# A change to a kernel

A Trainium2 kernel in raw Bass. Each change is traced through the code before it is run; then its result is given, and at the end why.

## The inputs

From the reference program:

~~~python
D_MODEL = 1024
BATCH = 1
SEQ = 512
DEPTH = 1
ATTN_HEADS = 8
HEAD_DIM = 64
ATTN_WIDTH = ATTN_HEADS * HEAD_DIM
CONV_GROUPS = 8
CONV_CH = D_MODEL - ATTN_WIDTH
MIX_WIDTH = ATTN_WIDTH + CONV_CH
IN_COLS = 3 * ATTN_WIDTH + 2 * CONV_CH
CONV_KERNEL = 31
MOBA_BLOCK = 256
MOBA_TOPK = 3
Q_CHUNK = 128
NUM_BUCKETS = 32
MAX_DISTANCE = 128
D_FF = -(-8 * D_MODEL // (3 * 256)) * 256
RMS_EPS = 1e-6
LN_EPS = 1e-5
NEG_INF = -1e30
ATTN_SCALE = HEAD_DIM ** -0.5
DEPTH_2 = 2
ROT_DIM = HEAD_DIM // 4
ROPE_THETA = 500000.0
Q_BLOCK = 128
EPS = 1e-6
FOX_HEADS = D_MODEL // (2 * HEAD_DIM)
FOX_WIDTH = FOX_HEADS * HEAD_DIM
FOX_FGATE_BIAS = 3.0
DIFF_V_DIM = 2 * HEAD_DIM
DIFF_HEADS = D_MODEL // (2 * DIFF_V_DIM)
DIFF_WIDTH = DIFF_HEADS * DIFF_V_DIM
DSA_HEADS = D_MODEL // (2 * HEAD_DIM)
DSA_NOPE = HEAD_DIM - ROT_DIM
DSA_WIDTH = DSA_HEADS * HEAD_DIM
DSA_KV_RANK = 128
IDX_HEADS = 4
IDX_DIM = 64
IDX_TOPK_MAX = 256
SB_HEADS = D_MODEL // (2 * HEAD_DIM)
D_FF_2 = 2816
def setup_inputs(seed=0):
    out = dict(first_inputs(seed))
    for name, value in second_inputs(seed + 1).items():
        if name != "x":
            out[name + "_2"] = value
    return out
def setup_inputs(seed=0):
    import zlib
    import numpy as np
    out = dict(_drawn_inputs(seed))
    spreads = {}
    factors = {'mix_norm_g': 3.44,
     'conv_ln_g': 2.782,
     'ffn_norm_g': 3.068,
     'ffn_norm_2': 2.965,
     'final_norm_2': 8.077,
     'ev_fgate_b_2': 26.624,
     'ev_subln_2': 4.281,
     'od_kv_norm_2': 8.0,
     'ffn_conv_b_2': 2.908}
    for name, (base, spread) in spreads.items():
        noise = np.random.default_rng([zlib.crc32(name.encode()), seed]).standard_normal(out[name].shape)
        drawn = base * np.exp(spread * noise) if base else spread * noise
        out[name] = __import__('jax').numpy.asarray(drawn.astype(out[name].dtype))
    for name, factor in factors.items():
        out[name] = (out[name] * factor).astype(out[name].dtype)
    return out
~~~

## The kernel

This version passes the check below. Parts that the changes do not touch are left out, as marked.

~~~python
from contextlib import ExitStack
import math
import numpy as np
import concourse.bass as bass
from concourse import mybir
F32 = mybir.dt.float32
F32R = mybir.dt.float32r
BF16 = mybir.dt.bfloat16
I32 = mybir.dt.int32
ALU = mybir.AluOpType
ACT = mybir.ActivationFunctionType
AX = mybir.AxisListType
P = 128
S = 512
D = 1024
DC = D // P
HD = 64
# ... lines 18 to 27 left out
SCALE = HD ** -0.5
# ... lines 29 to 43 left out
    _o += 4 if _name.startswith("down") else _k
NSLAB = _n
DOWN_K = (8, 8, 6)
COL = {}
# ... lines 48 to 54 stand in the diff
NCOL = _c
FILLS = [("norm0", 8, 8), ("att1", 8, 4), ("norm1", 8, 8), ("norm3", 8, 8), ("att2", 8, 4),
         ("norm4", 8, 8), ("norm5", 8, 8), ("att3", 8, 0), ("norm6", 8, 8)]
FILL, LOWS = {}, {}
# ... lines 59 to 69 left out
QKV = {"in1": 0, "in2": 6, "in3": 19}
# ... lines 71 to 118 left out
SEMS = (
    "consts", "add0", "pos_in", "bias_in", "rows_out", "bias_out", "fg_out", "nc_in",
    "whi", "wlo", "slab",
    "sq", "sums", "root", "rstd", "u",
    "ahi", "alo", "x",
    "gains", "sq3", "acc", "acc2", "acc3", "afree", "r23_act", "r23_dve", "rtok_mm", "rtok", "evg", "ev",
# ... lines 125 to 131 stand in the diff
    "sc", "taken", "ex", "rc", "pr", "tr", "pt", "pv", "v_shift", "dv",
    "df_e2", "df_sq", "df_sum", "df_ln", "df_root", "oev",
)
def build(nc, weights, vectors, x_in, positions, bias_rows, buckets, uk, uv,
          squares, ramp, out):
    ctx = ExitStack()
    decay_dram = nc.dram_tensor("decay_rows_scratch", (HEADS, S), F32, kind="Internal").ap()
    rows_dram = nc.dram_tensor("bias_rows_scratch", (HEADS, 640), F32, kind="Internal").ap()
    with ctx:
        def sb(name, shape, dt=F32):
            return ctx.enter_context(nc.sbuf_tensor(name, shape, dt))
        sb("to_kilobyte", [P, 224])
        xT = sb("xT", [P, DC, S])
        a_hi = sb("a_hi", [P, DC, S], F32R)
        a_lo = sb("a_lo", [P, DC, S], F32R)
        raw = sb("raw", [P, 2, 2048])
        w_hi = sb("w_hi", [P, 2, 2048], F32R)
        w_lo = sb("w_lo", [P, 2, 2048], F32R)
        tmp = sb("tmp", [P, 6, S])
# ... lines 151 to 163 stand in the diff
        def area(*wanted):
            with ExitStack() as here:
                return [here.enter_context(nc.sbuf_tensor(n, s, d)) for n, s, d in wanted]
# ... lines 167 to 173 left out
        ring2, pT2, qk2, v2, ncb, cq_t = area(
# ... lines 175 to 177 left out
        ring3, pT3, qk3, v3, ckv, v4, wuk, wuv, iwq, score, selm, max8 = area(
# ... lines 179 to 184 left out
        RING = {1: ring1, 2: ring2, 3: ring3}
        PT = {1: pT1, 2: pT2, 3: pT3}
        QK = {1: qk1, 2: qk2, 3: qk3}
# ... lines 188 to 193 stand in the diff
        def lane_rows(lane):
            return slice(HD * lane, HD * lane + HD)
        def lane_ring(u, lane):
            return RING[u.t][:, (2 * u.n + lane) % 8, 0:u.w]
        def lane_scores(u, lane):
            pair = 0 if shared(u) else u.n % 2
            return ps[:, 2 * pair + lane, 0:u.w]
        def shared(u):
            return u.t == 2 and u.n < ALONE or u.t == 3 and u.n < ALONE3
        def evicted(run, i):
# ... lines 204 to 206 left out
            return u if u is not None and u.last and u.kind != "diff" else None
        def lanes_of(u):
            return (0,) if u.kind == "diff" else (0, 1)
        sem = {name: ctx.enter_context(nc.semaphore("s_" + name)) for name in SEMS}
# ... lines 211 to 213 left out
        block = ctx.enter_context(nc.Block())
        def ready_x(k, c):
            return DC * (k - 1) + c + 1
# ... lines 217 to 223 stand in the diff
                sp.dma_start(raw[:, n, :], weights[n]).then_inc(landed[n], 16)
            with sp.Fori(0, NSLAB // 2 - 1) as i:
                for j in range(2):
                    sp.wait_ge(sem["wlo"], i * 2 + (j + 1))
                    sp.dma_start(raw[:, j, :], weights[i * 2 + (j + 2)]).then_inc(landed[j], 16)
            for c in range(DC):
                sp.wait_ge(sem["x"], DC * UPDATE["norm7"] + c + 1)
                sp.dma_start(out[c], xT[:, c, :]).then_inc(s_out, 16)
            sp.wait_ge(s_out, 16 * DC)
        @block.gpsimd
        def _(pool):
            def wait(name, value):
                pool.wait_ge(sem[name], value)
# ... lines 237 to 255 left out
            for c in range(1, 6):
                for squares_in, first, total, name in (("sq", 0, 3, "acc2"), ("sq3", 2, 5, "acc3")):
# ... lines 258 to 261 left out
                    nc.gpsimd.tensor_tensor(tmp[:, total, :], tmp[:, first if c == 1 else total, :],
                                            tmp[:, first + step * (c % 2), :], ALU.add).then_inc(sem[name], 1)
            wait("fg_dve", 4)
            pool.dma_start(decay_dram, fg[:, 2, :]).then_inc(sem["fg_out"], 16)
            wait("fg_out", 16)
            for h in range(HEADS):
                row = bass.AP(tensor=decay_dram.tensor, offset=h * S, ap=[[0, P], [1, S]])
                pool.dma_start(ncb[:, h, :], row).then_inc(sem["nc_in"], 16)
            wait("nc_in", 16 * HEADS)
            wait("cq_ev", 1)
            for u in runs_of(2)[1]:
# ... lines 273 to 275 left out
                for lane in range(2):
                    h = 2 * u.p + lane
                    nc.gpsimd.tensor_scalar(tmp[:, a + lane, 0:u.w], ncb[:, h, 0:u.w],
                                            cq_t[:, u.qt, h:h + 1], None, ALU.add).then_inc(sem["age"], 1)
                wait("age", 2 * u.m + 2)
                own = tmp[:, a:a + 2, u.w - P:u.w]
                nc.gpsimd.tensor_tensor(own, own, tri_b.unsqueeze(1).to_broadcast([P, 2, P]), ALU.add
                                        ).then_inc(sem["dec"], 1)
# ... lines 284 to 288 left out
            wait("qkv", QKV["in3"] + 9)
# ... lines 290 to 293 left out
        def _(pe):
            def wait(name, value):
                pe.wait_ge(sem[name], value)
# ... lines 297 to 334 left out
            def late_sum(k):
                wait("acc", 7 * LATE[k] + 7)
                pe.matmul(ps[:, BT, :], ones, tmp[:, 3, :], start=True, stop=True).then_inc(sem["sums"], 1)
# ... lines 338 to 381 left out
            def token_rows(roots):
                for t in range(QT):
                    m = pe.transpose(ps[:, 6, t * P:(t + 1) * P], roots[:, t * P:(t + 1) * P], ident)
                m.then_inc(sem["rtok_mm"], 1)
            def ffn_down(name, f, k):
# ... lines 387 to 398 left out
                    if p and k == 7:
                        norm_sum(k, 2 * p - 2)
                        norm_sum(k, 2 * p - 1)
# ... lines 402 to 412 stand in the diff
                    wait("taken", 2 * u.n)
                elif u.n >= 2:
                    wait("taken", 2 * (u.n - 1))
                if u.kind == "diff" and u.first:
                    wait("rope", 5 + u.p)
                if u.kind == "fox" and u.first and u.p % 2 == 0:
                    wait("qkv", QKV["in2"] + (9 if u.p == 0 else 12))
                if u.t == 2 and u.n == ALONE:
                    wait("qkv", QKV["in2"] + 13)
                if u.t == 1 and u.n < 2:
                    wait("qkv", 5 + u.n)
                if u.kind == "sb" and u.m == 0:
                    wait("qkv", QKV["in3"] + 10)
                if u.n == ALONE3:
                    wait("qkv", QKV["in3"] + 11)
                if u.kind == "dsa" and u.m == 0:
                    wait("rope", 16)
                for lane in range(2):
# ... lines 431 to 433 left out
                    else:
                        c = 8 if u.kind in ("diff", "sb") else 0
                        qq, kk = QK[u.t][f, c + u.p, q], QK[u.t][f, c + 4 + u.p, 0:u.w]
                    m = pe.matmul(lane_scores(u, lane), qq, kk, start=True, stop=u.kind != "sb")
                    if u.kind != "sb":
                        m.then_inc(sem["sc"], 1)
                if u.kind == "sb":
                    for lane in range(2):
                        pe.matmul(lane_scores(u, lane)[:, u.w - P:u.w], ident_b[:, :], causal[:, 385:513],
                                  start=False, stop=True).then_inc(sem["sc"], 1)
# ... lines 444 to 451 stand in the diff
                    if u.kind == "fox" and u.m == 3 and lane:
                        wait("df_ln", DIFFH)
                    e = lane_ring(u, lane)
                    for b in range(u.qt + 1):
                        m = pe.transpose(ps[:, BT + lane, b * P:(b + 1) * P], e[:, b * P:(b + 1) * P], ident)
                    m.then_inc(sem["tr"], 2 if diff else 1)
            def values(u):
                wait("pt", 2 * u.n + 2)
                if u.first and u.group >= 2:
                    wait("oev", u.group - 1)
                if u.t == 2 and u.first and u.p % 2 == 0:
                    j = {"diff": (6, 7), "fox": (10, 13)}[u.kind][u.p // 2]
                    wait("qkv", QKV["in2"] + j)
                if u.kind == "diff" and u.m == 0:
                    wait("rtok", 1)
                    wait("cq_ev", 1)
                if u.kind == "sb" and u.m == 0:
# ... lines 469 to 485 left out
            def expand_values(t):
                if t == 0:
                    pe.wait_ge(sem["l3_in"], 32)
                    wait("kv_dve", 2)
                    wait("lg_relu", 12)
# ... lines 491 to 501 left out
            def filler(name, j, step):
                n = BASE[name] + j
                if step == 0:
                    wait("wlo", n + 1)
                    wait("qkv", QKV[name] + (j if name == "in2" else j - 1))
# ... lines 507 to 538 left out
            pe.wait_ge(sem["consts"], 32)
            wait("add0", DC - 1)
            pe.matmul(ps[:, BT, :], ones, tmp[:, 3, :], start=True, stop=True).then_inc(sem["sums"], 1)
# ... lines 542 to 567 left out
            pe.matmul(ps[:, 6, 0:2], sq_f[0:HD, 0, :], small[0:HD, 0:2], start=True,
# ... lines 569 to 574 left out
            for bank, tiles in ((BT, (3, 0, 1)), (BT + 1, (5, 2, 4))):
                for k, part in enumerate(tiles):
                    pe.matmul(ps[:, bank, :], ones, tmp[:, part, :], start=k == 0, stop=k == 2
                              ).then_inc(sem["sums"], 1)
            for j in range(1, 6):
                project("in2", j, tokens=j >= 5)
                if j == 4:
                    wait("r23_dve", 2)
                    wait("lam_act", 1)
                    token_rows(r23)
                    wait("fg_dve", 4)
                    for t in range(QT):
# ... lines 587 to 596 stand in the diff
            ffn_down("down2", 1, 5)
            def latent():
                wait("kv_sq", 1)
                wait("rtok", 2)
                pe.matmul(ps[:, 6, :], ones, tmp[:, 2, :], start=True, stop=True).then_inc(sem["kv_sum"], 1)
            def index_logits(b):
                for h in range(IDXH):
                    g = (QT - 1 - b) * IDXH + h
                    if g >= IDXH:
                        wait("lg_relu", g - IDXH + 1)
                    elif h == IDXH - 1:
                        wait("kv_root", 1)
                    f = slice(HD * (h % 2), HD * (h % 2) + HD)
# ... lines 610 to 613 left out
            project("in3", 1)
            wait("rstd", ROOT[5])
            token_rows(tmp[:, 5, :])
            wait("qkv", QKV["in3"] + 1)
# ... lines 618 to 629 stand in the diff
            wait("iw_ev", 1)
            index_logits(3)
            project("in3", 4)
            index_logits(2)
# ... lines 634 to 647 stand in the diff
            expand_keys(0)
            expand_keys(1)
            project("in3", 9)
# ... lines 651 to 657 left out
        def _(act):
            A = nc.scalar
            def wait(name, value):
                act.wait_ge(sem[name], value)
# ... lines 662 to 680 left out
            def root(k):
# ... lines 682 to 685 left out
                A.activation(tmp[:, 5, :], tmp[:, 4, :], ACT.Exp, scale=-0.5).then_inc(sem["rstd"], 1)
# ... lines 687 to 729 left out
            def roots_twice():
# ... lines 731 to 734 left out
                A.activation(tmp[:, 0, :], tmp[:, 4, :], ACT.Exp, scale=-0.5).then_inc(sem["r23_act"], 1)
                A.activation(tmp[:, 1, :], tmp[:, 4, :], ACT.Exp, scale=-1.0).then_inc(sem["r23_act"], 1)
# ... lines 737 to 740 left out
                A.activation(tmp[:, 1, :], tmp[:, 4, :], ACT.Exp, scale=-0.5).then_inc(sem["r23_act"], 1)
# ... lines 742 to 765 left out
            def ffn_conv(name, f):
                cols = COL["ffn2" if f == 1 else "ffn3"]
                with act.Fori(0, FC // 2) as i:
                    act.preload_act_table_set("silu_and_others")
                    for j in range(2):
# ... lines 771 to 774 left out
                        for g in (1, 0):
# ... lines 776 to 783 left out
                            A.activation(tmp[:, 3 + j if g else 2, :], tmp[:, g, :], ACT.Identity,
                                         bias=b, scale=w).then_inc(sem["lin"], 1)
# ... lines 786 to 789 left out
            def exps(u):
                for lane in range(2):
                    slot = (2 * u.n + lane) % 8
                    wait("taken", 2 * u.n + lane + 1)
                    e = lane_ring(u, lane)
                    A.activation(e, e, ACT.Exp, bias=stat[:, slot, 0:1], scale=-1.0,
                                 accum_out=stat[:, slot, 1:2]).then_inc(sem["ex"], 1)
            def sticks(u):
                if u.n >= 4:
                    wait("tr", 2 * (u.n - 4) + 2)
                for lane in range(2):
                    wait("sc", 2 * u.n + lane + 1)
                    A.activation(lane_ring(u, lane), lane_scores(u, lane), ACT.Sigmoid, scale=-1.0
                                 ).then_inc(sem["taken"], 1)
            def move(u):
                if u.n >= 2:
                    wait("pv", u.n - 1)
                if u.kind == "sb" and u.m == 0:
                    wait("dv", 5)
                for lane in lanes_of(u):
                    diff = u.kind == "diff"
# ... lines 811 to 816 stand in the diff
                n, kind = len(run), run[0].kind
                ends = {i: u for i, u in enumerate(run) if u.last}
                for i in range(-AHEAD, n + 6):
                    a = i + AHEAD
                    if a < n:
                        if run[a].kind == "sb":
# ... lines 823 to 827 left out
                    norms = {k: ends[i - k] for k in (2, 4) if i - k in ends and ends[i - k].kind == "diff"}
                    if 4 in norms:
                        u = norms[4]
                        wait("df_sum", u.p + 1)
                        A.activation(tmp[:, 0, :], ps[:, BT + 1, :], ACT.Ln, bias=col("eps"),
                                     scale=1.0 / P).then_inc(sem["df_ln"], 1)
# ... lines 834 to 851 left out
                    if 4 in norms:
                        u = norms[4]
                        wait("df_ln", u.p + 1)
                        A.activation(tmp[:, 0, :], tmp[:, 0, :], ACT.Exp, scale=-0.5).then_inc(sem["df_root"], 1)
# ... lines 856 to 864 left out
            act.wait_ge(sem["consts"], 32)
            split(0)
            root(0)
# ... lines 868 to 874 stand in the diff
                         ).then_inc(sem["rope_act"], 1)
            for j in range(10):
                n, o = BASE["in1"] + j, PAIR["in1"] + j
                if j < 4:
                    wait("slab", n + 1)
                    if j == 0:
                        wait("rope_act", 3)
# ... lines 882 to 886 left out
                if j >= 4:
                    wait("slab", n + 1)
                    bank = ps[:, 2 * (o % 2):2 * (o % 2) + 2, :]
                    if j < 8:
                        A.activation(qk1[:, 2 * (j - 4):2 * (j - 4) + 2, :], bank, ACT.Copy,
                                     scale=SCALE if j < 6 else 1.0).then_inc(sem["qkv"], 1)
                    else:
                        A.copy(v1[:, :, 256 * (j - 8):256 * (j - 7)], bank.rearrange(
                            "p b (t c) -> p (b t) c", c=256)).then_inc(sem["qkv"], 1)
# ... lines 896 to 904 left out
            A.activation(tmp[:, 5, :], tmp[:, 4, :], ACT.Exp, scale=-0.5).then_inc(sem["ln_act"], 1)
            for c in range(4):
                wait("ln_dve", 5 + c)
                A.activation(tmp[:, c, :], cacc[:, c, :], ACT.Silu, bias=col("ln_b", c),
                             scale=col("ln_g", c)).then_inc(sem["ln_act"], 1)
# ... lines 910 to 917 left out
            for j in range(6):
                split(BASE["in2"] + j + 2)
                if j == 0:
                    wait("fg_dve", 1)
                    A.activation(fg[:, 1, :], fg[:, 0, :], ACT.Abs).then_inc(sem["fg_act"], 1)
                    wait("fg_act", 1)
                    A.activation(fg[:, 1, :], fg[:, 1, :], ACT.Exp, scale=-1.0).then_inc(sem["fg_act"], 1)
# ... lines 925 to 930 stand in the diff
            late_down("down2", 5)
            root(5)
# ... lines 933 to 938 stand in the diff
                    wait("qkv", QKV["in3"] + 3)
                    A.activation(tmp[:, 2, :], ckv[:, :], ACT.Square).then_inc(sem["kv_sq"], 1)
                if j == 3:
                    wait("kv_sum", 1)
                    A.activation(tmp[:, 4, :], ps[:, 6, :], ACT.Ln, bias=col("eps"), scale=1.0 / RANK
                                 ).then_inc(sem["kv_root"], 1)
                    wait("kv_root", 1)
                    A.activation(tmp[:, 3, :], tmp[:, 4, :], ACT.Exp, scale=-0.5).then_inc(sem["kv_root"], 1)
                if 3 <= j < 6:
                    b = 6 - j
                    for h in range(IDXH):
# ... lines 950 to 955 left out
                        A.activation(tmp[:, LOGIT_TILE[h], 0:P * (b + 1)], ps[:, LOGIT_BANK[h], 0:P * (b + 1)],
                                     ACT.Relu).then_inc(sem["lg_relu"], 1)
# ... lines 958 to 967 left out
        def _(dve):
            Vv = nc.vector
            def wait(name, value):
                dve.wait_ge(sem[name], value)
# ... lines 972 to 981 left out
            def normed(k, name):
                split(0)
                wait("rstd", ROOT[k])
                for c in range(DC + 1):
                    if c < DC:
                        if c >= 2:
                            wait("alo", LOWS[name] + c - 1)
                        Vv.scalar_tensor_tensor(out=tmp[:, 2 + c % 2, :], in0=xT[:, c, :],
                                                scalar=col("gain", DC * k + c), in1=tmp[:, 5, :],
                                                op0=ALU.mult, op1=ALU.mult).then_inc(sem["u"], 1)
                    if c:
                        low(c - 1, tmp[:, 2 + (c - 1) % 2, :], FILL[name] + c)
            def normed_residual(k):
                wait("rstd", ROOT[k])
                for c in range(DC):
                    Vv.scalar_tensor_tensor(out=xT[:, c, :], in0=xT[:, c, :],
                                            scalar=col("gain", DC * k + c), in1=tmp[:, 5, :],
                                            op0=ALU.mult, op1=ALU.mult).then_inc(sem["x"], 1)
# ... lines 1000 to 1077 left out
            def ffn_conv(name, f):
                cols = COL["ffn2" if f == 1 else "ffn3"]
                with dve.Fori(0, FC // 2) as i:
                    for j in range(2):
# ... lines 1082 to 1090 left out
                        for tap in (1, 0):
                            for g in (1, 0):
# ... lines 1093 to 1098 left out
                                to = tmp[:, 3 + j if g else 2, lag:S]
# ... lines 1100 to 1115 left out
            def taps(count):
                for _ in range(count):
# ... lines 1118 to 1122 left out
                    if j == 0:
                        wait("glu", c + 1)
                        Vv.tensor_scalar(cacc[:, c, :], src, col("conv_w", c * TAPS), col("conv_b", c),
                                         ALU.mult, ALU.add).then_inc(sem["taps"], 1)
                    else:
                        wait("taps", latest[c])
                        Vv.scalar_tensor_tensor(out=cacc[:, c, :], in0=src, scalar=col("conv_w", c * TAPS + j),
                                                in1=cacc[:, c, :], op0=ALU.mult, op1=ALU.add
# ... lines 1131 to 1133 left out
            def move_features(name, j, dst, scale, halves=2, pair=None):
                n, o = BASE[name] + j, PAIR[name] + j
                wait("slab", n + 1)
                bank = 2 * (o % 2 if pair is None else pair)
                rows = (r23[:, :] if name == "in2" else tmp[:, 5, :]).unsqueeze(1).to_broadcast([P, halves, S])
                Vv.scalar_tensor_tensor(out=dst, in0=ps[:, bank:bank + halves, :], scalar=scale, in1=rows,
                                        op0=ALU.mult, op1=ALU.mult).then_inc(sem["qkv"], 1)
            def move_tokens(name, j, v, c0, pair=None):
                n, o = BASE[name] + j, PAIR[name] + j
                wait("slab", n + 1)
                bank = 2 * (o % 2 if pair is None else pair)
                Vv.tensor_tensor(v[:, :, c0:c0 + 256], ps[:, bank:bank + 2, :].rearrange(
                    "p b (t c) -> p (b t) c", c=256), small[:, 8:12].unsqueeze(2).to_broadcast([P, QT, 256]),
# ... lines 1147 to 1155 stand in the diff
                Vv.tensor_tensor(x, x, sc, ALU.add).then_inc(sem["rope"], 1)
            def taken(u):
                if u.n >= 4:
                    wait("tr", 2 * (u.n - 4) + 2)
                if u.kind == "diff" and u.m == 3:
                    wait("rope", 8)
                for lane in range(2):
                    h = 2 * u.p + lane
                    slot = (2 * u.n + lane) % 8
                    dst, src = lane_ring(u, lane), lane_scores(u, lane)
                    wait("sc", 2 * u.n + lane + 1)
                    if u.kind == "moba":
                        mask = bias_t[:, h, 0:u.w][:, ::-1]
                    elif u.kind == "fox":
                        wait("dec", u.m + 1)
                        mask = tmp[:, 2 + (2 * u.m + lane) % 4, 0:u.w]
                    elif u.kind == "diff":
# ... lines 1173 to 1176 left out
                    Vv.tensor_tensor_reduce(out=dst, in0=src, in1=mask, scale=-1.0, scalar=3e38, op0=ALU.add,
                                            op1=ALU.min, accum_out=stat[:, slot, 0:1]).then_inc(sem["taken"], 1)
            def sb_left(u):
                for lane in range(2):
                    wait("taken", 2 * u.n + lane + 1)
                    back = lane_ring(u, lane)[:, ::-1]
                    Vv.tensor_tensor_scan(back, back, back, 1.0, ALU.mult, ALU.bypass).then_inc(sem["pr"], 1)
            def factors(u):
# ... lines 1185 to 1188 left out
                if u.kind != "diff":
                    for lane in range(2):
                        e = lane_ring(u, lane)
                        Vv.tensor_scalar(e, e, stat[:, a + lane, 2:3], None, ALU.mult).then_inc(sem["pr"], 1)
# ... lines 1193 to 1206 left out
            def attend(run, spare=lambda i: None, filled={}):
# ... lines 1208 to 1210 left out
                for i in range(-AHEAD, n + 6):
# ... lines 1212 to 1233 left out
                    if i - 5 in ends and ends[i - 5].kind == "diff":
                        u = ends[i - 5]
                        wait("df_root", u.p + 1)
                        Vv.scalar_tensor_tensor(out=qk2[:, 8 + u.p, :], in0=ps[:, BO + u.group % 2, :],
                                                scalar=small[:, 6:7], in1=tmp[:, 0, :], op0=ALU.mult,
                                                op1=ALU.mult).then_inc(sem["oev"], 1)
# ... lines 1240 to 1249 left out
            dve.wait_ge(sem["consts"], 32)
# ... lines 1251 to 1255 left out
            Vv.tensor_tensor(both[1], both[0], both[1], ALU.mult).then_inc(sem["gains"], 1)
# ... lines 1257 to 1264 left out
            rope_step(Vv.tensor_scalar(ang, pos, col("freq"), None, ALU.mult))
# ... lines 1266 to 1279 left out
            wait("rope_act", 3)
# ... lines 1281 to 1309 left out
            for c in range(4):
                Vv.scalar_tensor_tensor(out=cacc[:, c, :], in0=ps[:, BT, :], scalar=-1.0 / 512,
                                        in1=cacc[:, c, :], op0=ALU.mult, op1=ALU.add).then_inc(sem["ln_dve"], 1)
            wait("ln_act", 6)
            for c in range(4):
                wait("ln_dve", c + 1)
                Vv.tensor_tensor(cacc[:, c, :], cacc[:, c, :], tmp[:, 5, :], ALU.mult).then_inc(sem["ln_dve"], 1)
# ... lines 1317 to 1320 left out
            lam = vec[0:HD, COL["lam"]:COL["lam"] + 4]
            Vv.tensor_tensor(small[0:HD, 0:2], lam[:, 0:2], lam[:, 2:4], ALU.mult).then_inc(sem["lam_dve"], 1)
            late_down("down1", "norm3", 2)
            wait("r23_act", 3)
            Vv.tensor_tensor(tmp[:, 2, :], ps[:, BT + 1, :], tmp[:, 1, :], ALU.mult).then_inc(sem["r23_dve"], 1)
            wait("r23_act", 5)
            Vv.tensor_tensor(r23[:, :], tmp[:, 0, :], tmp[:, 1, :], ALU.mult).then_inc(sem["r23_dve"], 1)
            wait("lam_act", 1)
            Vv.tensor_tensor(small[:, 4:5], small[:, 3:4], small[:, 2:3], ALU.subtract).then_inc(sem["lam_dve"], 1)
            wait("lam_dve", 2)
# ... lines 1331 to 1336 stand in the diff
                    wait("slab", n + 1)
                    wait("r23_dve", 2)
                    Vv.tensor_tensor(fg[:, 0, :], ps[0:HEADS, 2 * (o % 2), :], r23[0:HEADS, :], ALU.mult
                                     ).then_inc(sem["qkv"], 1)
                    wait("qkv", QKV["in2"] + 1)
                    Vv.tensor_scalar(fg[:, 0, :], fg[:, 0, :], vec[0:HEADS, COL["fgate_b"]:COL["fgate_b"] + 1],
                                     None, ALU.add).then_inc(sem["fg_ev"], 1)
                    wait("fg_ev", 1)
                    Vv.tensor_scalar(fg[:, 2, :], fg[:, 0, :], 0.0, None, ALU.min).then_inc(sem["fg_dve"], 1)
# ... lines 1346 to 1350 left out
                for c in range(2 * j - 2, 2 * j) if 1 <= j < 5 else ():
                    Vv.scalar_tensor_tensor(out=xT[:, c, :], in0=xT[:, c, :], scalar=col("gain", DC * 2 + c),
                                            in1=tmp[:, 0, :], op0=ALU.mult, op1=ALU.mult).then_inc(sem["x"], 1)
# ... lines 1354 to 1356 left out
                if j == 1:
                    wait("fg_act", 3)
                    Vv.tensor_tensor(fg[:, 2, :], fg[:, 2, :], fg[:, 1, :], ALU.subtract).then_inc(sem["fg_dve"], 1)
                    wait("fg_dve", 2)
                    Vv.tensor_tensor_scan(fg[:, 1, :], fg[:, 2, :], fg[:, 2, :], 0.0, ALU.add, ALU.bypass
                                          ).then_inc(sem["fg_dve"], 1)
                    wait("fg_dve", 3)
                    Vv.tensor_scalar(fg[:, 2, :], fg[:, 1, :], -1.0, None, ALU.mult).then_inc(sem["fg_dve"], 1)
                if 2 <= j < 6:
                    for r in (2 * (j - 2), 2 * (j - 2) + 1) if j < 5 else ():
                        rope(2, r, 8 + r)
                if j == 5:
                    wait("cq_mm", 1)
                    Vv.tensor_copy(cq_t[:, :, :], ps[:, 7, 0:QT * 8].rearrange("p (t h) -> p t h", h=HEADS)
                                   ).then_inc(sem["cq_ev"], 1)
                    wait("cq_ev", 1)
            attend(UNITS[2], lambda i: rope(2, 8 + i, 16 + i) if i in (-2, -1) else None, FILLED)
            late_phase("out2", "norm4", 4)
# ... lines 1375 to 1380 stand in the diff
            def top_rounds(count):
                def replace(k):
                    b, r = rounds[k]
# ... lines 1384 to 1387 left out
                first, end = done_top[0], min(done_top[0] + count, len(rounds))
                for k in range(first, end):
                    b, r = rounds[k]
                    same = k > first and rounds[k - 1][0] == b
# ... lines 1392 to 1396 left out
                    if k > first and not same:
                        replace(k - 1)
                if end > first:
                    replace(end - 1)
                done_top[0] = end
            def index_scores():
                wait("iw_tr", 1)
                Vv.tensor_scalar(iwq[:, :, :], ps[:, 7, :].rearrange("p (t f) -> p t f", f=P)[:, :, 32:36],
                                 IDXH ** -0.5, None, ALU.mult).then_inc(sem["iw_ev"], 1)
# ... lines 1406 to 1408 left out
            def add_heads(b):
                for h in range(IDXH):
                    g = (QT - 1 - b) * IDXH + h
                    wait("lg_relu", g + 1)
# ... lines 1413 to 1417 left out
            def value_steps():
                wait("v_shift", 32)
                wait("v_mm", 4)
                wait("rope", 16)
# ... lines 1422 to 1427 left out
            for j in range(11):
# ... lines 1429 to 1445 left out
                if j == 1:
# ... lines 1447 to 1450 left out
                    wait("rope", 9)
                    Vv.tensor_scalar(qk3[:, 0, :], qk3[:, 0, :], col("rope_rows"), None, ALU.mult
                                     ).then_inc(sem["kv_dve"], 1)
# ... lines 1454 to 1487 left out
            def latent_masks():
# ... lines 1489 to 1492 left out
                for b in range(3):
                    Vv.tensor_scalar(selm[:, b + 1, 0:P * (b + 2)], score[:, b, 0:P * (b + 2)], TAKEN / 2, NEG,
                                     ALU.is_gt, ALU.mult).then_inc(sem["selm"], 1)
# ... lines 1496 to 1500 left out
def bucket_rows():
    dist = np.arange(640) - 127
    d = np.maximum(dist, 1).astype(np.float64)
    large = 16 + (np.log(d / 16) / math.log(8.0) * 16).astype(np.int64)
    bucket = np.where(dist < 16, dist, np.minimum(large, 31))
# ... lines 1506 to 1518 stand in the diff
    out = []
    for cols in columns:
        cols = np.concatenate([cols, np.full(256 - len(cols), -1)]).astype(np.int64)
        out.append(w[:, cols].reshape(K // P, P, 256).transpose(1, 0, 2))
    return out
def pack_weights(w_in, w_out, w_gate, w_up, w_down, ev_in, ev_out, od_in, od_out, ffn_in, ffn_out):
    r = lambda a, n: np.arange(a, a + n)
    none = lambda n: np.full(n, -1)
    every = [r(256 * j, 256) for j in range(4)]
    res = []
    def down(w):
        for full in slabs(w, every):
            for k0 in (0, 8, 16):
                part = full[:, k0:k0 + 8]
                if part.shape[1] < 8:
                    part = np.concatenate([part, np.zeros((P, 8 - part.shape[1], 256), np.float32)], axis=1)
                res.append(part)
    res += slabs(w_in, [np.concatenate([r(1536 + P * j, P), r(2048 + P * j, P)]) for j in range(4)]
                 + [r(256 * j, 256) for j in range(6)])
    res += slabs(w_out, every)
    both = np.concatenate([w_gate, w_up], axis=1)
    halves = [np.concatenate([r(P * j, P), r(FF + P * j, P)]) for j in range(FC)]
# ... lines 1541 to 1549 left out
    res += slabs(od_in, [
        np.concatenate([r(ckr, 16), none(16), r(ciw, 4), none(28), r(ckr, 16), none(48), r(cik, 64), r(cik, 64)]),
# ... lines 1552 to 1555 left out
    return np.stack(res).reshape(len(res), P, 2048)
def pack_vectors(gains, conv_w, conv_b, ln_g, ln_b, ffn_w, ffn_b, subln, kv_norm, fgate_b, lams):
    v = np.zeros((P, NCOL), np.float32)
    def put(name, a):
        v[:a.shape[0], COL[name]:COL[name] + a.shape[1]] = a
    put("gain", np.concatenate([g.reshape(DC, P).T for g in gains], axis=1))
    put("conv_w", conv_w.T.reshape(4, P, TAPS).transpose(1, 0, 2).reshape(P, 4 * TAPS))
    for name, a in (("conv_b", conv_b), ("ln_g", ln_g), ("ln_b", ln_b)):
        put(name, a.reshape(4, P).T)
    for layer, name in enumerate(("ffn2", "ffn3")):
        both = np.concatenate([ffn_w[layer], ffn_b[layer][None]], axis=0)
        put(name, both.reshape(4, 2, FC, P).transpose(3, 2, 1, 0).reshape(P, FC * 8))
    put("subln", subln.reshape(P, 1))
    put("kv_norm", kv_norm.reshape(P, 1))
    put("fgate_b", fgate_b.reshape(HEADS, 1))
    put("lam", np.stack(lams, axis=1))
    row = np.arange(P) % HD
# ... lines 1573 to 1578 stand in the diff
def kernel(**inputs):
    import concourse.bacc as bacc
    from concourse.bass_utils import run_bass_kernel_spmd
    a = {k: np.asarray(v) for k, v in inputs.items()}
    nc = bacc.Bacc("TRN2", target_bir_lowering=False, num_devices=1)
    bias_rows = np.concatenate([a["rel_bias"], np.full((1, HEADS), NEG, np.float32)], axis=0)
    uk = a["od_w_uk_2"][0].transpose(1, 2, 0)
    uk = np.concatenate([np.zeros((HEADS, 16, RANK), np.float32), uk], axis=1)
# ... lines 1587 to 1613 left out
~~~

## The check

Each version is built for the chip and then run in the instruction-level simulator with its race detector on. The run must end, and the outputs must be finite and agree with the reference within bounds. A version can fail by a data race, a semaphore race, a deadlock, NaN or inf, wrong values, a read of memory that it has not written, or a refusal by the build. The simulator fills memory that was never written with NaN and refuses most reads of bytes that still belong to an earlier tile. The race detector takes semaphore waits and drains, with what follows from them, as order. Queue order serves between TensorE's matmuls and transposes, except in the row-tile case below; on another engine it does not order a compute instruction's write after an earlier compute instruction's read, whatever the distance. It also counts as data races, when nothing orders them, two engines on one PSUM bank and 32-partition quadrant, reads included; two matmuls from different row tiles of one tiling mode into one bank and quadrant; and two Pool instructions in which different Q7 cores both read or both write the same 16 partitions, the cores being counted from each operand's start partition. A wait on an engine's compute instruction covers its earlier compute instructions. Most reads of SBUF or PSUM bytes last written under another tensor's name are refused, padding included.

## Change 1, to the kernel above

~~~diff
--- before.py
+++ after.py
@@ -48,7 +48,7 @@
 _c = 0
 for _name, _k in [("gain", 8 * DC), ("conv_w", 4 * TAPS), ("conv_b", 4), ("ln_g", 4), ("ln_b", 4),
                   ("ffn2", FC * 8), ("ffn3", FC * 8), ("subln", 1), ("kv_norm", 1), ("fgate_b", 1),
-                  ("lam", 4), ("freq", 1), ("rope_rows", 1), ("half_pi", 1), ("eps", 1), ("ln_eps", 1),
+                  ("lam", 4), ("freq", 1), ("rope_rows", 1), ("rot_sign", 1), ("half_pi", 1), ("eps", 1), ("ln_eps", 1),
                   ("one", 1)]:
     COL[_name] = _c
     _c += _k
@@ -125,7 +125,7 @@
     "lin", "fconv", "fstep", "silu", "h", "hhi", "hlo",
     "pad", "glu_g", "glu", "taps", "ln_sum", "ln_act", "ln_dve", "brow_mm", "brow_ev", "masks",
     "rope_dve", "rope_act",
-    "qkv", "rot", "rope_t", "rope_c", "rope", "fg_ev", "fg_act", "fg_dve", "cq_mm", "cq_ev", "age", "dec",
+    "qkv", "partners", "rot_even", "rot_odd", "rope_t", "rope_c", "rope", "fg_ev", "fg_act", "fg_dve", "cq_mm", "cq_ev", "age", "dec",
     "lam_dve", "lam_mm", "lam_act",
     "l3_in", "kv_sq", "kv_sum", "kv_root", "kv_dve", "v_mm", "v_ev", "k_mm", "k_ev", "iw_tr", "iw_ev",
     "lg_mm", "lg_relu", "score", "top8", "topr", "selm",
@@ -151,13 +151,13 @@
         cosT = sb("cosT", [P, S])
         sinT = sb("sinT", [P, S])
         vec = sb("vec", [P, NCOL])
-        sq_f = sb("sq_f", [P, 3, P])
+        sq_f = sb("sq_f", [P, 2, P])
         causal = sb("causal", [P, 520], BF16)
         ident_b = sb("ident_b", [P, P], BF16)
         small = sb("small", [P, 16])
         stat = sb("stat", [P, 8, 4])
-        sb("to_kilobyte2", [P, 208])
-        ones, ident, rotm = sq_f[:, 0, :], sq_f[:, 1, :], sq_f[:, 2, :]
+        sb("to_kilobyte2", [P, 335])
+        ones, ident = sq_f[:, 0, :], sq_f[:, 1, :]
         tri_b = causal[:, 384:512]
         def col(name, i=0):
             return vec[:, COL[name] + i:COL[name] + i + 1]
@@ -188,6 +188,8 @@
         V = {1: v1, 2: v2, 3: v3}
         ps = ctx.enter_context(nc.psum_tensor("ps", [P, 8, 512], F32))
         BX, BT, BO = 3, 4, 6
+        PARTNER = {(t, pair): 6 if (t, pair) == (2, 3) else 2 * (pair % 2)
+                   for t, first in ((2, 0), (3, 4)) for pair in range(first, first + 4)}
         v_plain, v_steps = pT3, (cosT, sinT, wuv)
         KEYS = (1, 2, 3, 0)
         LOGIT_BANK, LOGIT_TILE = (7, 4, 5, 6), (0, 1, 2, 4)
@@ -217,7 +219,7 @@
         @block.sync
         def _(sp):
             sp.dma_start(vec[:, :], vectors).then_inc(sem["consts"], 16)
-            sp.dma_start(sq_f[:, :, :], squares[:, 0:3, :]).then_inc(sem["consts"], 16)
+            sp.dma_start(sq_f[:, :, :], squares[:, :, :]).then_inc(sem["consts"], 16)
             for c in range(0, DC, 2):
                 sp.dma_start(xT[:, c, :], x_in[c]).then_inc(s_x[c], 16)
             for n in range(2):
@@ -402,11 +404,6 @@
                 if k == 7:
                     norm_sum(k, 6)
                     norm_sum(k, 7)
-            def rotate(t, r, chunk):
-                if r >= 2:
-                    wait("rope_t", r - 1)
-                pe.matmul(ps[:, BT + r % 2, :], rotm, QK[t][:, chunk, :], start=True,
-                          stop=True).then_inc(sem["rot"], 1)
             def scores(u):
                 q = slice(u.qt * P, (u.qt + 1) * P)
                 if shared(u):
@@ -444,8 +441,6 @@
             def turn(u):
                 for lane in lanes_of(u):
                     diff = u.kind == "diff"
-                    if diff and u.m == 0:
-                        wait("rope_t", 8)
                     wait("pr", 2 * u.n + (2 if diff else lane + 1))
                     if u.n >= 1:
                         wait("pt", 2 * (u.n - 1) + (2 if diff else lane + 1))
@@ -587,10 +582,6 @@
                         m = pe.transpose(ps[:, 7, t * 8:t * 8 + 8], fg[:, 1, t * P:(t + 1) * P],
                                          sq_f[0:HEADS, 1, 0:HEADS])
                     m.then_inc(sem["cq_mm"], 1)
-                if j >= 2:
-                    for r in (2 * (j - 2), 2 * (j - 2) + 1):
-                        wait("qkv", QKV["in2"] + j)
-                        rotate(2, r, 8 + r)
             attend(UNITS[2], STEPS)
             out_proj("out2", "att2")
             ffn_up("up2", "norm4", 4)
@@ -618,12 +609,7 @@
             for t in range(QT):
                 m = pe.transpose(ps[:, 7, t * P:(t + 1) * P], qk3[:, 0, t * P:(t + 1) * P], ident)
             m.then_inc(sem["iw_tr"], 1)
-            rotate(3, 8, 0)
-            rotate(3, 9, 1)
             project("in3", 2, halves=(0,))
-            wait("qkv", QKV["in3"] + 2)
-            rotate(3, 10, 2)
-            rotate(3, 11, 3)
             project("in3", 3)
             latent()
             wait("rope", 12)
@@ -634,14 +620,9 @@
             project("in3", 5)
             index_logits(1)
             project("in3", 6)
-            wait("lg_relu", 12)
-            rotate(3, 12, 4)
-            rotate(3, 13, 5)
             expand_values(0)
             expand_values(1)
             project("in3", 7, tokens=True)
-            rotate(3, 14, 6)
-            rotate(3, 15, 7)
             expand_values(2)
             expand_values(3)
             project("in3", 8, tokens=True)
@@ -811,6 +792,15 @@
                     wait("tr", 2 * u.n + (2 if diff else lane + 1))
                     A.copy(PT[u.t][:, (2 * u.n + lane) % 4, 0:u.w], ps[:, BT + lane, 0:u.w]
                            ).then_inc(sem["pt"], 2 if diff else 1)
+            def partners(t, pair, chunk):
+                if pair >= 2:
+                    wait("rope", 2 * pair - 2)
+                rows, slot = QK[t][:, chunk:chunk + 2, :], PARTNER[t, pair]
+                to = RING[t][:, slot:slot + 2, :]
+                for base in (0, HD):
+                    for a, b in ((0, 8), (8, 0)):
+                        act.dma_start(to[base + a:base + a + 8, :, :], rows[base + b:base + b + 8, :, :]
+                                      ).then_inc(sem["rot_odd" if pair % 2 else "rot_even"], 16)
             def out_chunk(u):
                 return (4 if u.kind in ("diff", "sb") else 0) + u.p
             def attend(run, filled={}, spare=lambda i: None):
@@ -868,7 +858,7 @@
             parts("norm0")
             split(1)
             wait("rope_dve", 7)
-            A.activation(sinT[:, :], cosT[:, :], ACT.Sin).then_inc(sem["rope_act"], 1)
+            A.activation(sinT[:, :], cosT[:, :], ACT.Sin, scale=col("rot_sign")).then_inc(sem["rope_act"], 1)
             A.activation(tmp[:, 1, :], cosT[:, :], ACT.Abs).then_inc(sem["rope_act"], 1)
             wait("rope_act", 2)
             A.activation(cosT[:, :], tmp[:, 1, :], ACT.Sin, bias=col("half_pi"), scale=-1.0
@@ -925,6 +915,11 @@
                     wait("fg_act", 2)
                     A.activation(fg[:, 1, :], fg[:, 1, :], ACT.Ln, bias=vec[0:HEADS, COL["one"]:COL["one"] + 1]
                                  ).then_inc(sem["fg_act"], 1)
+                    wait("partners", 1)
+                if j >= 1:
+                    if j < 5:
+                        wait("qkv", QKV["in2"] + j + 1)
+                        partners(2, j - 1, 8 + 2 * (j - 1))
             attend(UNITS[2], FILLED)
             late_phase("out2", 4)
             ffn_conv("up2", 1)
@@ -933,6 +928,14 @@
             for j in range(11):
                 if j < 10:
                     split(BASE["in3"] + j + 2)
+                if j == 0:
+                    wait("partners", 2)
+                if j < 2:
+                    wait("qkv", QKV["in3"] + j + 1)
+                    partners(3, 4 + j, 2 * j)
+                if j in (4, 5):
+                    wait("qkv", QKV["in3"] + j)
+                    partners(3, 2 + j, 2 * j - 4)
                 if j == 9:
                     act.preload_act_table_set("sigmoid_and_others")
                 if j == 2:
@@ -1147,9 +1150,10 @@
                     ALU.mult).then_inc(sem["qkv"], 1)
             def rope(t, r, chunk):
                 x = QK[t][:, chunk, :]
-                sc = RING[t][:, 6 + r % 2 if t == 2 and r >= 6 else r % 2, :]
-                wait("rot", r + 1)
-                Vv.tensor_tensor(sc, ps[:, BT + r % 2, :], sinT[:, :], ALU.mult).then_inc(sem["rope_t"], 1)
+                sc = RING[t][:, PARTNER[t, r // 2] + r % 2, :]
+                pair = r // 2
+                wait("rot_odd" if pair % 2 else "rot_even", 64 * (pair // 2 + 1))
+                Vv.tensor_tensor(sc, sc, sinT[:, :], ALU.mult).then_inc(sem["rope_t"], 1)
                 Vv.tensor_tensor(x, x, cosT[:, :], ALU.mult).then_inc(sem["rope_c"], 1)
                 wait("rope_t", r + 1)
                 wait("rope_c", r + 1)
@@ -1331,6 +1335,8 @@
             Vv.tensor_scalar(small[:, 5:6], small[:, 4:5], -LAM_INIT, None, ALU.add)
             Vv.tensor_scalar(small[:, 6:7], col("subln"), 1.0 - LAM_INIT, None, ALU.mult).then_inc(sem["lam_dve"], 1)
             wait("lam_dve", 3)
+            Vv.memset(ring2[:, 0:4, :], 0.0)
+            Vv.memset(ring2[:, 6:8, :], 0.0).then_inc(sem["partners"], 1)
             for j in range(6):
                 n, o = BASE["in2"] + j, PAIR["in2"] + j
                 if j == 0:
@@ -1375,6 +1381,7 @@
             ffn_conv("up2", 1)
             late_down("down2", "norm5", 5)
             wait("rstd", ROOT[5])
+            Vv.memset(ring3[:, 0:4, :], 0.0).then_inc(sem["partners"], 1)
             rounds = sorted((r + (0, 3, 6)[2 - b], 2 - b, b, r) for b in range(3) for r in range(TOPK // 8))
             rounds = [(b, r) for _, _, b, r in rounds]
             done_top, last_of = [0], {}
@@ -1506,13 +1513,7 @@
     bucket = np.where(dist < 0, 32, bucket)
     return (np.arange(33)[:, None] == bucket[None, :]).astype(np.float32)
 def square_tables():
-    i = np.arange(P)
-    rot = np.zeros((P, P), np.float32)
-    for base in (0, 64):
-        for r in range(8):
-            rot[base + 8 + r, base + r] = -1.0
-            rot[base + r, base + 8 + r] = 1.0
-    return np.stack([np.ones((P, P)), np.eye(P), rot], axis=1).astype(np.float32)
+    return np.stack([np.ones((P, P)), np.eye(P)], axis=1).astype(np.float32)
 def slabs(w, columns):
     K = w.shape[0]
     w = np.concatenate([w, np.zeros((K, 1), np.float32)], axis=1)
@@ -1573,6 +1574,7 @@
     inv = (np.float32(500000.0) ** (-np.arange(0, 16, 2, dtype=np.float32) / np.float32(16))).astype(np.float32)
     put("freq", np.where(row < 16, inv[row % 8], 0).astype(np.float32)[:, None])
     put("rope_rows", (row < 16).astype(np.float32)[:, None])
+    put("rot_sign", np.where(row < 8, -1, 1).astype(np.float32)[:, None])
     for name, value in (("half_pi", math.pi / 2), ("eps", EPS), ("ln_eps", LN_EPS), ("one", 1.0)):
         v[:, COL[name]] = value
     return v
~~~

### Trace

1. The hunks in order.
 - COL gains "rot_sign"; NCOL grows by one.
 - SEMS: "rot" goes; "partners", "rot_even", "rot_odd" arrive.
 - sq_f shrinks from 3 to 2 tables, the filler goes 208 to 335, and rotm goes.
 - PARTNER maps (layer, pair) to ring slots 0, 2, 0, 6 and 0, 2, 0, 2.
 - The squares load takes the whole table.
 - PE: rotate and all its calls go (banks BT, BT+1), with the waits on rope_t, qkv and one lg_relu.
 - ACT: partners() issues 4 DMAs per pair from qk2/qk3 to ring2/ring3; sinT gets a signed scale; calls stand in the in2 and in3 loops.
 - DVE: rope reads the ring slot instead of PSUM; memsets of ring2[0:4], ring2[6:8] and ring3[0:4].
 - Host: square_tables has two tables; rot_sign is packed.

2. Space. sq_f loses 128*4 = 512 bytes, vec gains 4, the filler gains 127*4 = 508. Net 0, so later addresses stay as they were. Remaining uses are sq_f[.., 0 or 1, ..], inside 2.

3. Arithmetic. The old matrix gave out[base+r] = -x[base+8+r] and out[base+8+r] = x[base+r]. The DMA with (a, b) = (0, 8) puts rows 8..15 in rows 0..7, and (8, 0) the reverse. rot_sign is -1 for row < 8, and sin(-angle) = -sin(angle). row = arange(P) % 64 covers both bases. cosT is taken from Abs of the unsigned angle, unchanged. Other rows have freq 0, so sin is 0 and the partner must only be finite. The values agree.

4. Are the untouched ring rows written first? `Vv.memset(ring2[:, 0:4, :], 0.0)`, then slots 6:8 with the increment; ACT waits partners 1 before pair 0. ring3 slots 0..3 are zeroed before partners 2, which ACT awaits before pair 4. DVE reads sc only after the DMA semaphore, whose DMAs were issued after that wait, so every row is written under the ring's name. In slots reused by pairs 2, 6 and 7 the other rows hold 0 * 0. Closed.

5. Semaphore counts. Each pair adds 4*16 = 64. Even pairs 0, 2, 4, 6 are awaited at 64, 128, 192, 256; odd pairs 1, 3, 5, 7 the same. The Trainium skill's DMA page warns that two in-flight DMAs sharing a semaphore can satisfy a partial count. Pair 2 first waits rope 2, after DVE passed rot_even 64; pair 3 waits rope 4, pair 4 rope 6, pair 5 rope 8, pair 6 rope 10, pair 7 rope 12. Each set is consumed before the next on its semaphore, and all four of a set are awaited in full. No mixing.

6. Layer 2 progress. ACT j=1 waits in2+2 and issues pair 0 from chunks 8, 9; j=2 pair 1; j=3 pair 2 after rope 2 (DVE j=2); j=4 pair 3 after rope 4 (DVE j=3). DVE j=2 needs pair 0, j=3 pair 1, j=4 pair 2, and the spare calls need pair 3. ACT splits slab j+2 before each wait, so slab j can be finished. No cycle.

7. Layer 2 ring reuse. Pair 1 now uses slots 2, 3, later written by taken of n=1. DVE's `wait("cq_ev", 1)` at j=5 covers its own earlier instructions, ropes 0..5 among them. Slots 6, 7 for r=6, 7 are the old ones. The DMA reads of a pair end before rope writes x in place, since rope waits for all 64.

8. Layer 3 progress. ACT j=0 waits in3+1 and issues pair 4 (chunks 0, 1); j=1 pair 5 (2, 3). Slab 2 feeds ckv with in3+3. j=4 waits in3+4 for chunks 4, 5; j=5 waits in3+5 for chunks 6, 7. PE waits rope 12 before index_logits(3), and those ropes need only pairs 4 and 5. index_logits(2) needs relus of j=3, index_logits(1) those of j=4. No cycle in the printed lines.

9. DMA legality. rotm was F32 and multiplied QK, and the rings are transposed against the F32 ident, so source and destination are most likely both F32 and no cast arises; their declarations are left out. Partitions come from dim 0; the later dims stay within the row.

10. PSUM waits removed. turn() lost rope_t 8, which guarded DVE's reads of BT; those reads are gone. The removed lg_relu 12 also stands in expand_values at t == 0. token_rows in layer 2 waits r23_dve 2. These close for the uses shown.

11. What else did "rot" order? rope does `Vv.tensor_tensor(x, x, cosT[:, :], ALU.mult)`, an in-place write of QK. For r=8, x is qk3[:, 0, :]. PE reads the same bytes: `m = pe.transpose(ps[:, 7, t * P:(t + 1) * P], qk3[:, 0, t * P:(t + 1) * P], ident)`, then `m.then_inc(sem["iw_tr"], 1)`. Before the change rotate(3, 8, 0) followed on PE, so DVE's wait rot 9 came after all four transposes.

12. Is that order replaced? DVE now waits rot_even 192. Pair 4's DMAs are issued by ACT after partners 2, in3+1 and rope 6, none of which comes after the transposes. PE reaches them after project("in3", 1), `wait("rstd", ROOT[5])`, token_rows and in3+1. DVE's wait for slab 1 covers project 1, which is earlier on PE. A wait on rtok_mm 2 covers token_rows, also earlier. Neither covers the transposes.

13. How much is exposed? DVE at j=1 has `wait("rope", 9)` and then multiplies qk3[:, 0, :] by rope_rows, which zeroes rows 16 to 63. The index weights sit in rows 32 to 35 and are what the transposes carry to ps bank 7 columns 32:36. The cosine multiply rewrites them by 1, the rope_rows multiply by 0. A late transpose would take zeros, and the accesses overlap in any case.

14. Can iw_tr restore the order? It is awaited on DVE in index_scores, as `wait("iw_tr", 1)`. The call is in left-out lines of the in3 loop. If it came before rope(3, 8, 0), the race would close. The printed consumer needs iw_ev only after project("in3", 3), latent and rope 12, so nothing forces an early call, and the old rot wait made one unnecessary. The printed lines give no order.

15. The other in-place ropes: PE's readers of qk2 8..15 wait rope 5+p, and dsa units wait rope 16; index logits come after rope 12. Only chunk 0 has a PE reader before its rope.

16. Forecast. Counts, values, space and DMA reuse hold. The one access left unordered in the printed code is PE's iw transposes of qk3[:, 0, :] against DVE's in-place rope and rope_rows writes, formerly ordered by the rot semaphore. A data race is expected first; the remaining doubt is where index_scores is called.

Verdict before the run: it fails with a data race (chance of passing: 36 in 100).

### Result

The version passed the check. It also gave the right result on a Trainium2 chip.

## Why change 1 passed

A near version failed with a semaphore race:

~~~text
SemaphoreRace: DVE (I-9423) waits for semaphore $152 s_rot >= 64, which can be met by Activation (I-7408) (incremented it to 16), Activation (I-7409) (incremented it to 32), Activation (I-7410) (incremented it to 48), Activation (I-7411) (incremented it to 64) and also by Activation (I-7410) (incremented it to 48), Activation (I-7411) (incremented it to 64), Activation (I-7416) (incremented it to 80), Activation (I-7417) (incremented it to 96): on hardware the wait may pass after either.
~~~

From that version to this one:

~~~diff
--- before.py
+++ after.py
@@ -126,5 +126,5 @@
     "pad", "glu_g", "glu", "taps", "ln_sum", "ln_act", "ln_dve", "brow_mm", "brow_ev", "masks",
     "rope_dve", "rope_act",
-    "qkv", "partners", "rot", "rope_t", "rope_c", "rope", "fg_ev", "fg_act", "fg_dve", "cq_mm", "cq_ev", "age", "dec",
+    "qkv", "partners", "rot_even", "rot_odd", "rope_t", "rope_c", "rope", "fg_ev", "fg_act", "fg_dve", "cq_mm", "cq_ev", "age", "dec",
     "lam_dve", "lam_mm", "lam_act",
     "l3_in", "kv_sq", "kv_sum", "kv_root", "kv_dve", "v_mm", "v_ev", "k_mm", "k_ev", "iw_tr", "iw_ev",
@@ -801,5 +801,5 @@
                     for a, b in ((0, 8), (8, 0)):
                         act.dma_start(to[base + a:base + a + 8, :, :], rows[base + b:base + b + 8, :, :]
-                                      ).then_inc(sem["rot"], 16)
+                                      ).then_inc(sem["rot_odd" if pair % 2 else "rot_even"], 16)
             def out_chunk(u):
                 return (4 if u.kind in ("diff", "sb") else 0) + u.p
@@ -1152,5 +1152,6 @@
                 x = QK[t][:, chunk, :]
                 sc = RING[t][:, PARTNER[t, r // 2] + r % 2, :]
-                wait("rot", 64 * (r // 2 + 1))
+                pair = r // 2
+                wait("rot_odd" if pair % 2 else "rot_even", 64 * (pair // 2 + 1))
                 Vv.tensor_tensor(sc, sc, sinT[:, :], ALU.mult).then_inc(sem["rope_t"], 1)
                 Vv.tensor_tensor(x, x, cosT[:, :], ALU.mult).then_inc(sem["rope_c"], 1)
~~~

The likeliest break was the count of the partner DMAs. Each pair adds 4 × 16 = 64. Pairs 0 and 1 have no `rope` wait, so both can be in flight. In the near version both raised `s_rot`. The message says its `>= 64` can be met by I-7408 to I-7411, or by I-7410, I-7411, I-7416 and I-7417. The second set lacks two transfers of the first group, likely pair 0, while DVE would read its rows.

Here `sem["rot_odd" if pair % 2 else "rot_even"]` splits neighbours. `wait("rope", 2 * pair - 2)` admits pair 2 only after ropes 0 and 1, which waited for pair 0's full 64. Pair 3 waits `rope` 4, and so on to pair 7 at 12, so only one pair is ever outstanding per semaphore. The waits are 64, 128, 192 and 256 on each. The same gate protects reused slots 0 and 1.

The rule is in the Trainium skill's DMA page (one semaphore per in-flight slot) and in the message.

The three memsets, the last two of which raise `partners`, supply the rows that the DMAs never write. The order of `iw_tr` before the rope of `qk3[:, 0, :]` is not visible in the printed lines. The race-free simulator run shows that some line supplies it.

The trace in hindsight. Step 5 traced the semaphore split correctly, though it did not say that pairs 0 and 1 overlap, which is why one semaphore failed in the near version. Step 14 went wrong. It noted that the call of `index_scores` is left out, then argued that "nothing forces an early call" and turned an unseen position into an expected race. It also assumed that the old `rot` wait was the only order between the `iw_tr` transposes and DVE's writes.

The print shows `wait("iw_tr", 1)` on DVE. It also shows left-out lines directly before `wait("rope", 9)` at `j == 1`, where the order can stand. That allowed an open question and no finding. Step 13's loss of rows 32 to 35 holds only if the transposes can be late, which the clean run excludes for the detector's order. The passing version has no such fault by its run. Step 16 repeats the unsupported race; step 15 is true: only chunk 0 has a PE reader before its rope.

To carry over. When DMA groups replace matmuls as a producer, check that no two groups counted by separate waits are in flight on one semaphore and that each reuse of it comes after the wait that counts the previous group or after the increments which that wait counts. When a removed wait also ordered another reader, leave the question open if the consumer's call site is not printed.
